# A change to a kernel

A Trainium2 kernel in raw Bass. Each change is traced through the code before it is run; then its result is given, and at the end why.

## The inputs

From the reference program:

~~~python
D_MODEL = 1024
BATCH = 1
SEQ = 256
DEPTH = 2
CHUNK = 64
NORM_EPS = 1e-6
A_HEAD_DIM = 64
A_WIDTH = D_MODEL // 2
A_HEADS = A_WIDTH // A_HEAD_DIM
A_DECAY_LORA = 64
A_ICLR_LORA = 64
A_VRES_LORA = 32
A_GATE_LORA = 128
A_GN_EPS = 64e-5
B_HEAD_DIM = 128
B_WIDTH = D_MODEL // 2
B_HEADS = B_WIDTH // B_HEAD_DIM
B_CONV = 4
EVEN_IN = 3 * A_WIDTH + 4 * B_WIDTH + 2 * B_HEADS
MIX_WIDTH = A_WIDTH + B_WIDTH
C_HEAD_DIM = 64
C_HEADS = D_MODEL // C_HEAD_DIM
C_WIDTH = C_HEADS * C_HEAD_DIM
C_WINDOW_CHUNKS = 8
C_MAX_REL = 256
D_FF = 4 * D_MODEL
PLE_DIM = 256
N_EVEN = (DEPTH + 1) // 2
N_ODD = DEPTH // 2
GRID_W = 64
CTX_LEN = 256
HEAD_DIM = 64
Q_BLOCK = 128
ROPE_THETA = 10000.0
EPS = 1e-6
MIX_HALF = D_MODEL // 2
NA_HEADS = MIX_HALF // HEAD_DIM
NA_WIN_R = 8
NA_WIN_C = 16
DA_VDIM = 2 * HEAD_DIM
DA_HEADS = MIX_HALF // DA_VDIM
GQA_Q_HEADS = MIX_HALF // HEAD_DIM
GQA_KV_HEADS = GQA_Q_HEADS // 4
HY_WIDTH = MIX_HALF
HY_EMB_DIM = 33
HY_FILTER_ORDER = 64
def setup_inputs(seed=0):
    out = dict(first_inputs(seed))
    for name, value in second_inputs(seed + 1).items():
        if name != "x":
            out[name + "_2"] = value
    return out
def setup_inputs(seed=0):
    import zlib
    import numpy as np
    out = dict(_drawn_inputs(seed))
    spreads = {}
    factors = {'rwkv_w1': 5.432,
     'rwkv_w2': 5.354,
     'rwkv_k_k': 3.618,
     'rwkv_ln_g': 2.963,
     'rwkv_ln_b': 6.437,
     'gdn_norm_g': 2.847,
     'attn_q_g': 8.0,
     'attn_k_g': 8.0,
     'ffn_conv_b_2': 8.0,
     'na_q_gain_2': 8.0,
     'na_k_gain_2': 8.0,
     'na_rpb_2': 200.0,
     'da_q_gain_2': 8.0,
     'da_k_gain_2': 8.0,
     'da_lambda_q1_2': 8.0,
     'da_lambda_k1_2': 6.979,
     'da_lambda_q2_2': 8.0,
     'da_lambda_k2_2': 8.0,
     'da_subln_gain_2': 6.721,
     'gqa_q_gain_2': 8.0,
     'gqa_k_gain_2': 8.0,
     'hy_conv_b_2': 5.446,
     'hy_freq_2': 8.0}
    for name, (base, spread) in spreads.items():
        noise = np.random.default_rng([zlib.crc32(name.encode()), seed]).standard_normal(out[name].shape)
        drawn = base * np.exp(spread * noise) if base else spread * noise
        out[name] = jnp.asarray(drawn.astype(out[name].dtype))
    for name, factor in factors.items():
        out[name] = (out[name] * factor).astype(out[name].dtype)
    return out
~~~

## The kernel

This version passes the check below. Parts that the changes do not touch are left out, as marked.

~~~python
from contextlib import ExitStack
import math
import numpy as np
import concourse.bass as bass
from concourse import mybir
ACT = mybir.ActivationFunctionType
ALU = mybir.AluOpType
AX = mybir.AxisListType
F32 = mybir.dt.float32
P = 128
D = 1024
KT = D // P
# ... lines 13 to 64 left out
def hyena_constants():
# ... lines 66 to 91 left out
    inv = np.concatenate([ire.reshape(2, P, n), iim.reshape(2, P, n), ilast[None]], 0).transpose(1, 0, 2)
    return (np.ascontiguousarray(np.concatenate([zt, dec], 1), np.float32),
# ... lines 94 to 102 stand in the diff
                + [(f"pproj{i}", 2048)] + [(f"pgate{i}.{h}", 4096) for h in range(2)])
    def ffn(i):
        return ([(f"cup{i}.{n}", 4096) for n in range(11)]
                + [(f"cdown{i}.{s}.{h}.{n}", 4096 if n < 2 else 3072) for s in range(2 - i) for n in range(3) for h in range(2)])
    plan += mlp(0) + [(f"qkv{i}", 4096) for i in range(6)] + [(f"aout{i}", 4096) for i in range(2)] + mlp(1)
    plan += [(f"win{i}", 4096) for i in (3, 4, 0, 1, 2, 5)] + [(f"wout{i}", 4096) for i in range(2)] + ffn(0)
    plan += [("hin1", 4096), ("hfilter", 3 * 64 + 1024), ("hin2", 4096), ("gq", 4096), ("gkv", 8 * 256), ("hin0", 4096)]
    plan += [(f"oout{i}", 4096) for i in range(2)] + ffn(1)
    return plan
COLS = {}
def column_plan():
    at, out = 0, {}
# ... lines 115 to 124 left out
    at, out = 0, {}
# ... lines 126 to 143 left out
    def one(self):
        self.n += self.by
        return self.by
    def wait_ge(self, sem, n):
        key = str(sem)
        if n > self.seen.get(key, 0):
            self.eng.wait_ge(sem, n)
            self.seen[key] = n
    def mark(self, *names):
        for name in names:
            self.marks[name] = (self.done, self.n)
def build(nc, T, out, counts):
    with ExitStack() as ctx:
# ... lines 157 to 160 left out
        tensor_done, scalar_done, vector_done = sem("tensor_done"), sem("scalar_done"), sem("vector_done")
# ... lines 162 to 173 left out
        HT = sb("HT", [P, KT, 512])
# ... lines 175 to 185 left out
        def K(name):
            a, n = KPLAN[name]
            return KC[:, a:a + n]
# ... lines 189 to 208 left out
        SM = small
# ... lines 210 to 213 left out
        def at(name):
            if name not in marks:
                unknown.add(name)
                return 0
            return marks[name][1]
# ... lines 219 to 222 left out
        def open_bank(name, b=None):
            if b is None:
                b = state["bank"] % 8
                state["bank"] += 1
            if state["last"][b]:
                reader, n = marks.get("read " + state["last"][b], (scalar_done, 0))
                pe.wait_ge(reader, n)
            state["last"][b] = name
            banks[name] = b
            return PS[b]
        def full(e, name):
            e.wait_ge(tensor_done, at(name))
            return PS[banks.get(name, 0)]
# ... lines 236 to 241 left out
        def mm(out_, lhsT, rhs, start, stop):
            return nc.tensor.matmul(out_, lhsT, rhs, start=start, stop=stop, skip_group_check=True)
# ... lines 244 to 246 left out
        def pe_feature_block(wname, label, tok=SEQ, kt=KT, tiles=4, act_of=None, m0=0, col=None, after=None):
# ... lines 248 to 265 left out
        def pe_token_blocks(wnames, kts, label, lhs, tiles=2):
# ... lines 267 to 283 left out
        def pe_token_pair(names, label, lhs, ready={}, between={}):
# ... lines 285 to 301 left out
        def pe_tile_block(wname, label, banks_of, tiles, ready, between={}):
# ... lines 303 to 326 left out
        def pe_seven(label, chunks, lhs, SA, TB, ready, bank=None, between={}):
# ... lines 328 to 361 left out
        def dve_left_sums(label, n, a, S, bufs=2):
# ... lines 363 to 375 left out
        def dve_right_sums(label, n, names, kt, TB):
# ... lines 377 to 383 left out
            T1, T2, T3, T4 = (TB[:, i, 0:hk, :] for i in range(4))
# ... lines 385 to 429 left out
        def pe_seven_rows(label, names, groups, S, T, act_of, n, seq=None, between={}):
# ... lines 431 to 471 left out
        def dve_row_sums(label, q, names, cols, S, which, prev=None):
# ... lines 473 to 490 left out
        def dve_token_sums(label, h0, h1, T, parts=(0, 1, 2, 3)):
# ... lines 492 to 558 left out
        def pe_turn(label, srcs, b=None):
# ... lines 560 to 564 left out
        def copy_out(e, label, dst, src=None):
            ps = full(e, label)
            s = ps[:, :] if src is None else src(ps)
            if e is act:
                nc.scalar.activation(dst, s, ACT.Copy).then_inc(e.done, e.one())
            else:
                nc.vector.tensor_copy(dst, s).then_inc(e.done, e.one())
            e.mark("read " + label)
# ... lines 573 to 577 left out
        ts = nc.vector.tensor_scalar
# ... lines 579 to 582 left out
        def act_turn_all(label, tiles):
            for t in tiles:
                for h in range(2):
                    n = f"{label} turned {t}.{h}"
                    ps = full(act, n)
                    activation(HT[:, 4 * h:4 * h + 4, t * P:(t + 1) * P], ps[:, :].rearrange("p (k c) -> p k c", k=4), ACT.Copy).then_inc(scalar_done, act.one())
# ... lines 589 to 602 left out
        def pe_head_norm(label, sq, n, which="head_ones"):
            pe.wait_ge(vector_done, at(label + " sq"))
            for i in range(n):
                ps = open_bank(f"{label} ss{i}")
                mm(ps[:, :], K(which), sq[:, i * 512:(i + 1) * 512], True, True).then_inc(tensor_done, pe.one())
                pe.mark(f"{label} ss{i}")
        def act_head_norm(label, sq, n, scale, eps="eps"):
            for i in range(n):
                ps = full(act, f"{label} ss{i}")
                activation(sq[:, i * 512:(i + 1) * 512], ps[:, :], ACT.Sqrt, bias=K(eps), scale=scale).then_inc(scalar_done, act.one())
# ... lines 613 to 615 left out
        def pe_pairs(label, steps, PB, between={}):
            n = len(steps)
            for i in range(n + 3):
# ... lines 619 to 644 left out
                if i >= 3 and steps[i - 3]["pv"]:
                    j = i - 3
                    u = steps[j]
                    pe.wait_ge(scalar_done, at(f"{label} pt out{j}.0"))
                    if not u["lam"]:
                        pe.wait_ge(vector_done, at(f"{label} pt out{j}.1"))
                    ps = open_bank(f"{label} o{j}", u["out_bank"])
                    for r, m, a, b, l, x, first, stop in u["pv"]:
                        last = mm(ps[r:r + m, a:b], l, x, first, stop)
# ... lines 654 to 660 stand in the diff
                if i < n:
                    u, st = steps[i], pair_stats(i)
# ... lines 663 to 665 left out
                    for s in range(2):
                        ps = full(act, f"{label} s{i}.{s}")
                        act.wait_ge(vector_done, at(f"{label} max{i}.{s}"))
                        for p, (a, b) in enumerate(u["parts"]):
                            c = s * np_ + p
                            src, sign = (PB[:, i % 3, s, a:b], -1.0) if u["added"] else (ps[:, a:b], 1.0)
                            activation(PB[:, i % 3, s, a:b], src, ACT.Exp, bias=st[:, c:c + 1], scale=sign,
                                       accum_out=st[:, 4 + c:5 + c]).then_inc(scalar_done, act.one())
# ... lines 674 to 678 left out
                if 2 <= i < n + 2:
                    j = i - 2
                    u = steps[j]
                    if u["free"] is not None:
                        act.wait_ge(tensor_done, at(f"{label} o{u['free']}"))
                    copy_out(act, f"{label} pt{j}.0", u["pt"][0], u["view"])
                    act.mark(f"{label} pt out{j}.0")
# ... lines 686 to 694 stand in the diff
                    for s in range(2):
                        ps = full(dve, f"{label} s{i}.{s}")
                        if u["added"]:
                            if i >= 3:
                                dve.wait_ge(tensor_done, at(f"{label} turned{i - 3}"))
                            for p, ((a, b), table) in enumerate(zip(u["parts"], u["added"][s])):
                                c = s * np_ + p
                                nc.vector.tensor_tensor_reduce(PB[:, i % 3, s, a:b], ps[:, a:b], table, -1.0, 3e38, ALU.add, ALU.min,
                                                               st[:, c:c + 1]).then_inc(vector_done, dve.one())
# ... lines 704 to 709 left out
                if 1 <= i < n + 1:
                    j = i - 1
                    u, st = steps[j], pair_stats(j)
                    np_ = len(u["parts"])
                    dve.wait_ge(scalar_done, at(f"{label} e{j}.1"))
                    nc.vector.reciprocal(st[:, 8:8 + 2 * np_], st[:, 4:4 + 2 * np_]).then_inc(vector_done, dve.one())
                    dve.wait_ge(vector_done, dve.n)
                    if u["lam"]:
                        stt(st[:, 12:12 + np_], st[:, 4:4 + np_], lam, st[:, 8 + np_:8 + 2 * np_], ALU.mult, ALU.mult).then_inc(vector_done, dve.one())
# ... lines 719 to 723 left out
                    else:
                        for s in range(2):
                            for p, (a, b) in enumerate(u["parts"]):
                                c = 8 + s * np_ + p
                                ts(PB[:, j % 3, s, a:b], PB[:, j % 3, s, a:b], st[:, c:c + 1], None, ALU.mult).then_inc(vector_done, dve.one())
                            dve.mark(f"{label} p{j}.{s}")
                if 2 <= i < n + 2 and not steps[i - 2]["lam"]:
                    j = i - 2
                    u = steps[j]
                    if u["free"] is not None:
                        dve.wait_ge(tensor_done, at(f"{label} o{u['free']}"))
                    copy_out(dve, f"{label} pt{j}.1", u["pt"][1], u["view"])
# ... lines 736 to 747 stand in the diff
                                                       sums[:, col:col + 1]).then_inc(vector_done, dve.one())
        ar = Arena()
        R, KF, VF, AV, KK, WI, WN, TMP = (ar.take(4, SEQ) for _ in range(8))
        YA, GA, YB = (ar.take(2, 512) for _ in range(3))
        base1 = ar.at
        VT, AT_, BT, KTM = (ar.take(2, 512) for _ in range(4))
        MRB, MRK = ar.take(16, P), ar.take(16, P)
        LT1, XI1, XT1 = ar.take(16, P), ar.take(16, P), ar.take(16, P)
        T1 = ar.take(6, 4, P)
# ... lines 757 to 763 left out
        JK0 = flat(MRB).rearrange("p (a b) -> p a b", a=2)
        LH = two(flat(MRK)[:, 512:1024])
        SHIFT = T1[:, 0:4, :, :].rearrange("p a c d -> p (a c d)").rearrange("p (k c) -> p k c", k=KT)
        MIXED = [flat(v).rearrange("p (k c) -> p k c", k=KT) for v in (LT1, XI1, XT1)]
# ... lines 768 to 774 stand in the diff
        PU = T1[:, 0:2].rearrange("p a c d -> p a (c d)")
        APT = TMP
        SAs, ST = flat(LT1)[:, 0:512], flat(LT1)[:, 512:768]
        SQ1 = flat(LT1)[:, 1024:2048].rearrange("p (t c) -> p t c", t=2)
        BON = SM[:, 16:32]
# ... lines 780 to 785 left out
        INVG = flat(AV)[:, 0:512]
# ... lines 787 to 795 left out
        BETA, GTt, GC = SM[:, 72:80], SM[:, 80:88], SM[:, 88:96]
        BEG, KDS, ZZ, ZN = SM[:, 96:104], SM[:, 104:112], SM[:, 112:120], SM[:, 120:128]
# ... lines 798 to 800 left out
        def b3(ap):
            return ap.rearrange("p (t h) -> p t h", t=2)
        def slot8(t, hd):
            return t * 8 + (hd % 2) * 4 + hd // 2
# ... lines 805 to 834 left out
        def dve_inverse_first(label, g, LT, XT, XI):
            s = slice(4 * g, 4 * g + 4)
            tt(XT[:, s, :], LT[:, s, :], rows(K("pair0"), 4), ALU.mult).then_inc(vector_done, dve.one())
            dve.wait_ge(vector_done, dve.n)
            tt(XT[:, s, :], XT[:, s, :], rows(K("ident"), 4), ALU.add).then_inc(vector_done, dve.one())
# ... lines 840 to 843 left out
        def dve_masked(label, k, g, masked, LT):
            if k > 1:
                dve.wait_ge(tensor_done, at(f"{label} {k - 1}.{g} LX"))
            tt(masked[g], LT[:, 4 * g:4 * g + 4, :], rows(K(f"pair{k}"), 4), ALU.mult).then_inc(vector_done, dve.one())
            dve.mark(f"{label} {k}.{g} masked")
# ... lines 849 to 858 left out
        def pe_ada(j, b=None):
            q = j % 12
            ps = open_bank(f"ada{j}", b)
            w = weight(f"ada{j // 12}.{q}").rearrange("p (k c) -> p k c", k=KT)
            for k in range(KT):
                r = 32 * (k % 4)
                last = mm(ps[r:r + 32, :], SCW[:, k, 22 - 2 * q:54 - 2 * q], w[:, k, :], k < 4, k >= 4)
            weight_used(last, f"ada{j // 12}.{q}")
            pe.mark(f"ada{j}")
        def dve_ada(j):
            ps = full(dve, f"ada{j}")
            if j % 12 == 0:
                if j:
                    dve.wait_ge(tensor_done, at(f"mod{j // 12 - 1}"))
                nc.vector.tensor_copy(ADR, ps[:, :]).then_inc(vector_done, dve.one())
            else:
                dve.wait_ge(vector_done, dve.n)
                tt(ADR, ADR, ps[:, :], ALU.add).then_inc(vector_done, dve.one())
            dve.mark(f"read ada{j}", f"ada row{j}")
        def pe_mod(i):
            pe.wait_ge(vector_done, at(f"ada row{12 * i + 11}"))
# ... lines 880 to 884 left out
        def dve_mod(i):
# ... lines 886 to 891 left out
            for m in (1, 4):
                c = MOD[:, i, 8 * m:8 * m + 8, :]
                ts(c, c, 1.0, None, ALU.add).then_inc(vector_done, dve.one())
            dve.wait_ge(vector_done, dve.n)
        def pe_lora_up():
            pe.wait_ge(scalar_done, at("lora hid"))
            w = weight("lora_out")[:, 0:1536].rearrange("p (k c) -> p k c", k=3)
            for h in range(2):
                ps = [open_bank(f"lora up{i}.{h}") for i in range(2)]
                for j in range(2):
                    m = 2 * h + j
                    for i in range(2):
                        r = slice(64 * i, 64 * i + 64)
                        last = mm(ps[i][:, j * SEQ:(j + 1) * SEQ], w[r, i, m * P:(m + 1) * P], LH[r, 0, :], True, True)
                last.then_inc(tensor_done, pe.one())
                pe.mark(f"lora up0.{h}", f"lora up1.{h}")
            for t in range(2):
                ps = open_bank(f"gate a{t}")
                mm(ps[:, :], LH[:, 1, t * P:(t + 1) * P], w[:, 2, :], True, True).then_inc(tensor_done, pe.one())
                pe.mark(f"gate a{t}")
            pe.mark("slot of lora_out")
            pe.wait_ge(scalar_done, at("kk sq"))
            ps = open_bank("kk ss")
            for g in range(4):
                last = mm(ps[32 * g:32 * g + 32, 0:SEQ], K("head_pick32"), SQK[:, g, :], True, True)
            last.then_inc(tensor_done, pe.one())
            pe.mark("kk ss")
        def pe_scores(n, a, b):
            for t in range(2):
                ps = [open_bank(f"{n}{2 * t + h}") for h in range(2)]
                for g in range(4):
                    for h in range(2):
                        r = slice(64 * h, 64 * h + 64)
                        last = mm(ps[h][:, g * P:(g + 1) * P], a[r, g, t * P:(t + 1) * P], b[r, g, t * P:(t + 1) * P], True, True)
                last.then_inc(tensor_done, pe.one())
                pe.mark(f"{n}{2 * t}", f"{n}{2 * t + 1}")
        def pe_half_block(wname, label, h, m0):
            if h == 0:
                state["block"] = weight(wname).rearrange("p (k c) -> p k c", k=KT)
            w = state["block"]
            name = f"{label}.{m0 // 2 + h}"
            ps = open_bank(name)
            for m in (2 * h, 2 * h + 1):
                for k in range(KT):
                    last = mm(ps[:, (m % 2) * SEQ:(m % 2 + 1) * SEQ], w[:, k, m * P:(m + 1) * P], HT[:, k, 0:SEQ], k == 0, k == KT - 1)
            if h:
                weight_used(last, wname)
            else:
                last.then_inc(tensor_done, pe.one())
            pe.mark(name)
# ... lines 942 to 952 left out
        def pe_bab():
            w = weight("bab")[:, 0:64].rearrange("p (k c) -> p k c", k=KT)
            ps = open_bank("ab")
            for t in range(2):
                for k in range(KT):
                    last = mm(ps[:, t * 8:t * 8 + 8], ht(k, t), w[:, k, :], k == 0, k == KT - 1)
            weight_used(last, "bab")
            pe.mark("ab")
# ... lines 961 to 976 left out
        def pe_decay():
            pe.wait_ge(vector_done, at("g wide"))
            ps = open_bank("gc")
            mm(ps[:, 0:8], K("upto"), GTt, True, True).then_inc(tensor_done, pe.one())
# ... lines 981 to 1049 left out
        def pe_bchunk_out(c):
# ... lines 1051 to 1060 left out
                last = mm(ps[r, h * P:(h + 1) * P], QK[r, t * 4 + h, r], VNb[r, h * P:(h + 1) * P], c == 0, True)
            last.then_inc(tensor_done, pe.one())
# ... lines 1063 to 1069 stand in the diff
            for k in range(KT):
                for i in range(2):
# ... lines 1072 to 1076 left out
            for k in range(KT):
                last = mm(ps[:, SEQ:512], w[:, k, P:SEQ], MIXED[2][:, k, :], k == 0, k == KT - 1)
# ... lines 1079 to 1086 stand in the diff
                for g in range(4):
                    r = slice(32 * g, 32 * g + 32)
                    last = mm(ps[g][:, 0:SEQ], K("head_sel")[r, :], INVK[r, :], True, True)
                last.then_inc(tensor_done, pe.one())
                pe.mark(*[f"kk wide{g}" for g in range(4)])
            pe_feature_block("rkv2", "raw v", after={0: spread_keys})
            pe.wait_ge(vector_done, at("tilde"))
            pe_scores("lt", AV, KK)
# ... lines 1095 to 1147 stand in the diff
                if t == 0:
                    for g in range(4):
                        pe.wait_ge(vector_done, at(f"rwkv 6.{g} X"))
                ps = open_bank(f"u{t}")
                for hd in range(8):
                    last = mm(ps[:, hd * 64:hd * 64 + 64], XT1[:, slot8(t, hd), :], LVT[:, t, hd * 64:hd * 64 + 64], True, True)
# ... lines 1154 to 1156 left out
                for hd in range(8):
                    g, r = hd // 2, 64 * (hd % 2)
                    last = mm(ps[r:r + 64, g * P:(g + 1) * P], AT_[:, t, hd * 64:hd * 64 + 64], XT1[:, slot8(t, hd), :], True, True)
# ... lines 1160 to 1201 left out
        def act_keep(n, i, dst, h):
            ps = full(act, f"raw {n}.{h}")
            for j in range(2):
                m = 2 * h + j
                activation(dst[:, m, :], ps[:, j * SEQ:(j + 1) * SEQ], ACT.Identity, scale=C("mu_keep", 4 * i + m)).then_inc(scalar_done, act.one())
            act.mark(f"kept {n}.{h}")
        def act_bq(j):
            ps = full(act, f"bq.{j}")
            for i in range(2):
                m = 2 * j + i
                activation(cv(m), ps[:, i * SEQ:(i + 1) * SEQ], ACT.Identity, scale=C("conv", 36 + m)).then_inc(scalar_done, act.one())
            act.mark(f"bq kept{j}")
        def act_mix():
            for h in range(2):
                act_keep("k", 1, KF, h)
            ps = full(act, "lora")
            activation(LH[64:P, 0, :], ps[64:P, 0:SEQ], ACT.Copy).then_inc(scalar_done, act.one())
            activation(LH[0:64, 0, :], ps[0:64, 0:SEQ], ACT.Tanh).then_inc(scalar_done, act.one())
            activation(LH[:, 1, :], ps[:, SEQ:512], ACT.Sigmoid).then_inc(scalar_done, act.one())
            act.mark("read lora", "lora hid")
# ... lines 1222 to 1229 stand in the diff
                    m = 2 * h + j
                    activation(TMP[:, m, :], ps[:, j * SEQ:(j + 1) * SEQ], ACT.Sigmoid, bias=C("w0", m)).then_inc(scalar_done, act.one())
                act.mark(f"read lora up0.{h}")
            act.mark("lora sig0")
            for h in range(2):
                ps = full(act, f"lora up1.{h}")
                for j in range(2):
                    m = 2 * h + j
                    activation(AV[:, m, :], ps[:, j * SEQ:(j + 1) * SEQ], ACT.Sigmoid, bias=C("a0", m)).then_inc(scalar_done, act.one())
                act.mark(f"read lora up1.{h}")
            act.mark("lora sig1")
            for t in range(2):
                copy_out(act, f"gate a{t}", GA[:, t, :])
# ... lines 1243 to 1248 stand in the diff
            activation(KK, KK, ACT.Exp, scale=-e).then_inc(scalar_done, act.one())
            act.wait_ge(scalar_done, act.n)
            activation(WI, WI, ACT.Exp, scale=-e).then_inc(scalar_done, act.one())
            act.mark("decays")
            for h in range(2):
                act_keep("v", 2, VF, h)
            for q in range(4):
                copy_out(act, f"lt{q}", LT1[:, 4 * q:4 * q + 4, :], lambda ps: k4(ps[:, :]))
            act.mark("lt out")
            for n, dst in (("at", AT_), ("bt", BT), ("kt", KTM), ("vt", VT)):
                for t in range(2):
# ... lines 1260 to 1269 stand in the diff
                for g in range(4):
# ... lines 1271 to 1277 stand in the diff
                    activation(SQ2, CVQK, ACT.Square).then_inc(scalar_done, act.one())
                    act.mark("bqk sq")
                if k == 4:
                    for t in range(2):
                        ps = full(act, f"gate b.{t}")
                        activation(GB[:, t, :], ps[:, :], ACT.Silu).then_inc(scalar_done, act.one())
                        act.mark(f"read gate b.{t}")
# ... lines 1285 to 1295 stand in the diff
                    act.wait_ge(vector_done, at("z"))
# ... lines 1297 to 1299 left out
                    activation(ZN, ZN, ACT.Ln, bias=K("one")).then_inc(scalar_done, act.one())
                    act.mark("softplus")
            for t in range(2):
                copy_out(act, f"betab{t}", BB[:, 4 * t:4 * t + 4, :], lambda ps: k4(ps[:, :]))
# ... lines 1304 to 1322 left out
            activation(SM[:, 48:64], SM[:, 32:48], ACT.Sqrt, bias=K("gn_eps"), scale=1.0 / 64).then_inc(scalar_done, act.one())
            act.mark("y root")
        def dve_mixed(n, i, dst, h):
            dve.wait_ge(scalar_done, at(f"kept {n}.{h}"))
            ps = PS[banks.get(f"raw {n}.{h}", 0)]
            for j in range(2):
                m = 2 * h + j
                stt(dst[:, m, 1:SEQ], ps[:, j * SEQ:(j + 1) * SEQ - 1], C("mu_proj", 4 * i + m), dst[:, m, 1:SEQ],
                    ALU.mult, ALU.add).then_inc(vector_done, dve.one())
            dve.mark(f"read raw {n}.{h}")
# ... lines 1333 to 1342 left out
        def dve_mask(n, dst, mask):
            for q in range(4):
                ps = full(dve, f"{n}{q}")
                tt(dst[:, 4 * q:4 * q + 4, :], k4(ps[:, :]), rows(K(mask), 4), ALU.mult).then_inc(vector_done, dve.one())
                dve.mark(f"read {n}{q}")
# ... lines 1348 to 1357 left out
        def dve_chunk_out(c):
            t, r = c // 2, slice(64 * (c % 2), 64 * (c % 2) + 64)
            if c < 3:
# ... lines 1361 to 1363 left out
                p3 = ps[:, 0:256].rearrange("p (g c) -> p g c", g=4)
                if c == 0:
                    tt(S3, p3, wl, ALU.mult).then_inc(vector_done, dve.one())
                else:
                    tt(S3, S3, p3, ALU.add).then_inc(vector_done, dve.one())
# ... lines 1369 to 1380 left out
        def dve_y_centre():
            dve.wait_ge(vector_done, dve.n)
            nc.vector.tensor_reduce(SM[:, 32:48], Y16, AX.X, ALU.add).then_inc(vector_done, dve.one())
            dve.wait_ge(vector_done, dve.n)
            ts(SM[:, 32:48], SM[:, 32:48], 1.0 / 64, None, ALU.mult).then_inc(vector_done, dve.one())
            dve.wait_ge(vector_done, dve.n)
            tt(Y16, Y16, bc(SM[:, 32:48], [P, 16, 64]), ALU.subtract).then_inc(vector_done, dve.one())
            dve.wait_ge(vector_done, dve.n)
        def dve_y_var():
            tt(Q16, Y16, Y16, ALU.mult).then_inc(vector_done, dve.one())
            dve.wait_ge(vector_done, dve.n)
            nc.vector.tensor_reduce(SM[:, 32:48], Q16, AX.X, ALU.add).then_inc(vector_done, dve.one())
            dve.wait_ge(vector_done, dve.n)
            dve.mark("y var")
        def dve_y_scale():
            dve.wait_ge(scalar_done, at("y root"))
            nc.vector.reciprocal(SM[:, 48:64], SM[:, 48:64]).then_inc(vector_done, dve.one())
            dve.wait_ge(vector_done, dve.n)
            tt(Y16, Y16, bc(SM[:, 48:64], [P, 16, 64]), ALU.mult).then_inc(vector_done, dve.one())
            tt(Q16, VT.rearrange("p t (h c) -> p (t h) c", h=8), bc(BON, [P, 16, 64]), ALU.mult).then_inc(vector_done, dve.one())
# ... lines 1401 to 1436 left out
        def dve_mix():
            dve.wait_ge(vector_done, dve.n)
            tt(SHIFT[:, :, 1:SEQ], HT[:, :, 0:SEQ - 1], HT[:, :, 1:SEQ], ALU.subtract).then_inc(vector_done, dve.one())
            ts(SHIFT[:, :, 0:1], HT[:, :, 0:1], -1.0, None, ALU.mult).then_inc(vector_done, dve.one())
# ... lines 1441 to 1445 left out
            for h in range(2):
                dve_mixed("k", 1, KF, h)
            dve.wait_ge(vector_done, dve.n)
            for g in range(4):
                ts(VN1[:, g, :], KF[:, g, :], C("k_k", g), None, ALU.mult).then_inc(vector_done, dve.one())
            dve.mark("vn")
            dve_mixed("r", 0, R, 0)
            dve.wait_ge(scalar_done, at("lora sig0"))
            dve.wait_ge(loaded["const"], at("const in"))
            for g in range(4):
                nc.vector.tensor_tensor_scan(WI[:, g, :], K("carry"), TMP[:, g, :], 0.0, ALU.mult, ALU.add).then_inc(vector_done, dve.one())
            dve.wait_ge(vector_done, dve.n)
# ... lines 1458 to 1464 stand in the diff
            dve.wait_ge(scalar_done, at("lora sig1"))
            for g in range(4):
# ... lines 1467 to 1472 stand in the diff
                dve.mark(f"read kk wide{g}")
            dve.wait_ge(scalar_done, at("decays"))
            dve.wait_ge(vector_done, dve.n)
            stt(KK, KK, -1.0, VN1, ALU.mult, ALU.mult).then_inc(vector_done, dve.one())
            tt(AV, AV, VN1, ALU.mult).then_inc(vector_done, dve.one())
            dve.wait_ge(vector_done, dve.n)
            for g in range(4):
                stt(TMP[:, g, :], R[:, g, :], C("r_k", g), KF[:, g, :], ALU.mult, ALU.mult).then_inc(vector_done, dve.one())
            tt(AV, AV, WN, ALU.mult).then_inc(vector_done, dve.one())
            dve.wait_ge(vector_done, dve.n)
            tt(KF, KF, WN, ALU.mult).then_inc(vector_done, dve.one())
            tt(R, R, WI, ALU.mult).then_inc(vector_done, dve.one())
            dve.mark("rkr", "tilde")
            for h in range(2):
                dve_mixed("v", 2, VF, h)
            dve.mark("v mixed")
# ... lines 1489 to 1508 stand in the diff
                    tt(b3(ZZ), b3(ZZ), rows(DTr, 2), ALU.add).then_inc(vector_done, dve.one())
                    dve.wait_ge(vector_done, dve.n)
                    stt(ZN, ZZ, -1.0, ZZ, ALU.mult, ALU.min).then_inc(vector_done, dve.one())
                    dve.mark("z")
                else:
                    dve.wait_ge(scalar_done, at("softplus"))
                    stt(ZZ, ZZ, 0.0, ZN, ALU.max, ALU.add).then_inc(vector_done, dve.one())
                    dve.wait_ge(vector_done, dve.n)
                    stt(b3(GTt), b3(ZZ), -1.0, rows(ALr, 2), ALU.mult, ALU.mult).then_inc(vector_done, dve.one())
                    dve.wait_ge(vector_done, dve.n)
                    nc.vector.tensor_copy(GW, bc(GTt, [P, 8, P])).then_inc(vector_done, dve.one())
                    nc.vector.tensor_copy(BW, bc(BETA, [P, 8, P])).then_inc(vector_done, dve.one())
# ... lines 1521 to 1544 stand in the diff
                    stt(cv(o + c), cv(o + c), gain, ps[:, a:a + SEQ], ALU.mult, ALU.mult).then_inc(vector_done, dve.one())
                dve.mark(f"read bqk wide{c}")
            dve.wait_ge(scalar_done, at("v silu"))
            dve.mark("bqk normed")
            dve_ada(8)
            dve_ada(9)
            dve.wait_ge(scalar_done, at("lv out"))
            for t in range(2):
                copy_out(dve, f"u{t}", PU[:, t, :])
                copy_out(dve, f"apt{t}", APT[:, :, t * P:(t + 1) * P], lambda ps: k4(ps[:, :]))
# ... lines 1555 to 1587 left out
            tt(BEG, BEG, BETA, ALU.mult).then_inc(vector_done, dve.one())
# ... lines 1589 to 1595 left out
            for k in range(1, 6):
# ... lines 1597 to 1616 left out
                if k == 1:
                    dve_mod(0)
                    tt(QK, QK, rows(K("upto"), 8), ALU.mult).then_inc(vector_done, dve.one())
                elif k == 2:
                    dve.wait_ge(scalar_done, at("kv out"))
                    tt(v8, v8, bc(BETA, [P, 8, P]), ALU.mult).then_inc(vector_done, dve.one())
# ... lines 1623 to 1709 left out
        def keep_and_square(label, dst, sq, view=None):
# ... lines 1711 to 1715 left out
        def dve_add(label, h, tiles, gate=None):
# ... lines 1717 to 1980 left out
        for g in range(8):
# ... lines 1982 to 1989 left out
            for a, b in ((0, SEQ), (P, SEQ)):
                for s in range(2):
                    hd = 2 * g + s
# ... lines 1993 to 2119 left out
        def dve_gate(i, s, j, before=None):
# ... lines 2121 to 2200 left out
        def dve_turned(label, t, scale, shift=None, parts=(0, 1)):
# ... lines 2202 to 2212 left out
        def act_turned(label, t, scale, shift, parts=(1,)):
            for h in parts:
                n = f"{label} turned {t}.{h}"
                ps = full(act, n)
                for k in range(4 * h, 4 * h + 4):
                    activation(HT[:, k, t * P:(t + 1) * P], ps[:, (k - 4 * h) * P:(k - 4 * h + 1) * P], ACT.Identity, bias=shift(t)[:, k:k + 1],
                               scale=scale(t)[:, k:k + 1]).then_inc(scalar_done, act.one())
# ... lines 2220 to 2290 left out
        def dve_ffn(i, S):
# ... lines 2292 to 2311 left out
            def conv(m, j):
                c, raw = cup_cv(i, j), cup_raw(i, j)[:, :, 0, :]
# ... lines 2314 to 2318 left out
            def gate(m, j, v):
# ... lines 2320 to 2402 left out
        for g in range(4):
            pt = PTN[g % 2]
            for c in range(3):
# ... lines 2406 to 2418 left out
                else:
                    u["pt"], u["view"] = [pt[:, s, 2:4, SEQ:512] for s in range(2)], lambda ps: ps[:, :].rearrange("p (a c) -> p a c", a=2)
                    for a, w in ((2, 512), (3, 512), (0, SEQ), (1, SEQ)):
                        for s in range(2):
                            hd = 2 * g + s
# ... lines 2424 to 2823 left out
        def act_odd():
            for t in (2, 3):
                act_rms("mod o", t, four(JK7[:, t % 2, :]))
            def hu_out(*banks_):
                for j in banks_:
                    ps = full(act, f"hu.{j}")
                    for i in range(2):
                        g = 2 * j + i
                        activation(UC[:, g, :], ps[:, i * SEQ:(i + 1) * SEQ], ACT.Identity, bias=C("hconv_b", g),
                                   scale=C("hconv_w", 12 + g)).then_inc(scalar_done, act.one())
# ... lines 2834 to 2870 left out
        def dve_odd():
# ... lines 2872 to 2876 left out
            def angle(j):
                ps = full(dve, f"filter mm{j}")
                ts(h, ps[0:64, 0:SEQ], C("hb", j)[0:64, :], C("hfreq")[0:64, :], ALU.add, ALU.mult).then_inc(vector_done, dve.one())
                dve.wait_ge(vector_done, dve.n)
                dve.mark(f"read filter mm{j}")
                ts(tmp, h, 1.0 / (2 * math.pi), ROUND, ALU.mult, ALU.add).then_inc(vector_done, dve.one())
                dve.wait_ge(vector_done, dve.n)
                ts(tmp, tmp, ROUND, None, ALU.subtract).then_inc(vector_done, dve.one())
# ... lines 2885 to 2889 left out
                ts(h, h, 3.1415925, -3.1415925, ALU.min, ALU.max).then_inc(vector_done, dve.one())
# ... lines 2891 to 2968 left out
            dve.wait_ge(scalar_done, at("gate out1.0.1"))
# ... lines 2970 to 2997 left out
        def _(pool):
# ... lines 2999 to 3004 left out
                return T["rowp"][0:1, a:a + c].broadcast_to([n, c])
            load("start", ALr, row("a_log"))
            load("start", DTr, row("dt"))
            group["start"].mark("start in", "rows 1c")
            e.wait_ge(tensor_done, at("ab"))
            for dst, n in ((LNG, "ln_g"), (LNB, "ln_b")):
                a, c = RPLAN[n]
                load("mix_rows", dst, T["rowp"][0:1, a:a + c].broadcast_to([P, c]).rearrange("p (a c) -> p a c", a=2))
            load("mix_rows", NG, row("gdn_g"))
# ... lines 3014 to 3074 left out
def lay_out(a):
# ... lines 3076 to 3082 left out
    def cols(prefix, w, at=0):
# ... lines 3084 to 3124 left out
    plan = weight_plan()
# ... lines 3126 to 3129 left out
    def col(v):
# ... lines 3131 to 3137 left out
    lam = [f[f"da_lambda_{n}_2"][0] for n in ("q1", "q2", "k1", "k2")]
# ... lines 3139 to 3152 left out
    for name, (at, n) in CPLAN.items():
# ... lines 3154 to 3179 left out
~~~

## The check

Each version is built for the chip and then run in the instruction-level simulator with its race detector on. The run must end, and the outputs must be finite and agree with the reference within bounds. A version can fail by a data race, a semaphore race, a deadlock, NaN or inf, wrong values, a read of memory that it has not written, or a refusal by the build. The simulator fills memory that was never written with NaN and refuses most reads of bytes that still belong to an earlier tile.

## Change 1, to the kernel above

~~~diff
--- before.py
+++ after.py
@@ -94,9 +94,9 @@
             np.ascontiguousarray(np.concatenate([fwd.reshape(P, -1), inv.reshape(P, -1)], 1), np.float32))
 def weight_plan():
     plan = []
-    plan += [("rkv1", 4096), ("rkv0", 4096), ("lora_in", 8 * 256), ("lora_out", 3 * 512), ("rkv2", 4096)]
+    plan += [("rkv1", 4096), ("lora_in", 8 * 256), ("rkv0", 4096), ("lora_out", 3 * 512), ("rkv2", 4096)]
     ada = [(f"ada{j // 12}.{j % 12}", 4096) for j in range(24)]
-    plan += [ada[0], ada[1], ("bqkv0", 4096), ada[2], ("bqkv1", 4096), ada[3], ("bqkv2", 4096), ada[4], ("bgate", 4096), ada[5], ("bab", 64)] + ada[6:]
+    plan += [ada[0], ada[1], ("bqkv0", 4096), ada[2], ("bqkv1", 4096), ada[3], ("bqkv2", 4096), ("bab", 64), ("bgate", 4096)] + ada[4:]
     plan += [(f"eout{i}", 4096) for i in range(2)]
     def mlp(i):
         return ([(f"up{i}.{n}", 4096) for n in range(8)] + [(f"down{i}.{h}.{n}", 4096) for n in range(4) for h in range(2)]
@@ -654,7 +654,7 @@
                     last.then_inc(tensor_done, pe.one())
                     pe.mark(f"{label} o{j}")
         def pair_stats(i):
-            return SM[:, 168 + 16 * (i % 4):184 + 16 * (i % 4)]
+            return SM[:, 168 + 16 * (i % 5):184 + 16 * (i % 5)]
         def act_pairs(label, steps, PB, between={}):
             n = len(steps)
             for i in range(n + 3):
@@ -686,9 +686,15 @@
                 if i >= 3 and steps[i - 3]["pv"] and not steps[i - 3]["lam"]:
                     u = steps[i - 3]
                     copy_out(act, f"{label} o{i - 3}", u["out"], lambda ps: ps[:, 0:u["out"].shape[-1]])
+                if i >= 3 and steps[i - 3]["lam"]:
+                    u, st = steps[i - 3], pair_stats(i - 3)
+                    ps = full(act, f"{label} o{i - 3}")
+                    for p, (o, col) in enumerate(u["out"]):
+                        activation(o, ps[:, p * P:(p + 1) * P], ACT.Copy, scale=st[:, 8 + p:9 + p]).then_inc(scalar_done, act.one())
+                    act.mark(f"read {label} o{i - 3}")
         def dve_pairs(label, steps, PB, lam=None, sums=None, junk=None, between={}):
             n = len(steps)
-            for i in range(n + 3):
+            for i in range(n + 4):
                 if i < n:
                     u, st = steps[i], pair_stats(i)
                     np_ = len(u["parts"])
@@ -736,12 +742,9 @@
                     dve.mark(f"{label} pt out{j}.1")
                 if i in between:
                     between[i]()
-                if i >= 3 and steps[i - 3]["lam"]:
-                    u, st = steps[i - 3], pair_stats(i - 3)
-                    ps = full(dve, f"{label} o{i - 3}")
-                    for p, (o, col) in enumerate(u["out"]):
-                        ts(o, ps[:, p * P:(p + 1) * P], st[:, 8 + p:9 + p], None, ALU.mult).then_inc(vector_done, dve.one())
-                    dve.mark(f"read {label} o{i - 3}")
+                if i >= 4 and steps[i - 4]["lam"]:
+                    u = steps[i - 4]
+                    dve.wait_ge(scalar_done, at(f"read {label} o{i - 4}"))
                     dve.wait_ge(vector_done, dve.n)
                     for p, (o, col) in enumerate(u["out"]):
                         nc.vector.tensor_tensor_reduce(junk[:, p * P:(p + 1) * P], o, o, 1.0, 0.0, ALU.mult, ALU.add,
@@ -768,7 +771,7 @@
         SQK, INVK = flat(MRK)[:, 1024:2048].rearrange("p (g c) -> p g c", g=4), flat(MRB)[:, 0:SEQ]
         VN1 = YA.rearrange("p t c -> p (t c)").rearrange("p (g c) -> p g c", g=4)
         LVT = flat(WN).rearrange("p (t c) -> p t c", t=2)
-        LAK = T1[:, 0:4, :, :].rearrange("p a c d -> p (a c) d")
+        LAK = MRK
         YA4 = flat(YA).rearrange("p (a c d) -> p a c d", a=2, c=4)
         MASKED1 = [T1[:, 0], T1[:, 1], YA4[:, 0], YA4[:, 1]]
         LX1 = [T1[:, 2 + g] for g in range(4)]
@@ -1063,7 +1066,6 @@
             pe.mark(f"ob{c}")
         def pe_mix():
             pe_feature_block("rkv1", "raw k")
-            pe_half_block("rkv0", "raw r", 0, 0)
             w = weight("lora_in")[:, 0:2048].rearrange("p (k c) -> p k c", k=KT)
             pe.wait_ge(vector_done, at("lora mixed1"))
             ps = open_bank("lora")
@@ -1079,8 +1081,9 @@
             last.then_inc(tensor_done, pe.one())
             pe.mark("lora", "slot of lora_in")
             pe.wait_ge(loaded["const"], at("const in"))
+            pe_half_block("rkv0", "raw r", 0, 0)
+            pe_lora_up()
             pe_half_block("rkv0", "raw r", 1, 0)
-            pe_lora_up()
             def spread_keys():
                 pe.wait_ge(vector_done, at("kk inv"))
                 ps = [open_bank(f"kk wide{g}") for g in range(4)]
@@ -1095,53 +1098,59 @@
             for n, src in (("at", KK), ("bt", AV), ("kt", KF)):
                 for t in range(2):
                     pe_turn(f"{n}{t}", [src[:, g, t * P:(t + 1) * P] for g in range(4)])
-            pe_scores("lak", KF, KK)
             pe.wait_ge(vector_done, at("v mixed"))
             for t in range(2):
                 pe_turn(f"vt{t}", [VF[:, g, t * P:(t + 1) * P] for g in range(4)])
             pe_ada(0)
             pe_ada(1)
             pe_half_block("bqkv0", "bq", 0, 0)
-            pe.wait_ge(vector_done, at("rkr"))
-            ps = open_bank("bonus")
-            for t in range(2):
-                for g in range(4):
-                    last = mm(ps[:, t * 8 + 2 * g:t * 8 + 2 * g + 2], TMP[:, g, t * P:(t + 1) * P], K("head_pick32")[:, 0:2], True, True)
-            last.then_inc(tensor_done, pe.one())
-            pe.mark("bonus")
-            pe.wait_ge(vector_done, at("lak ready"))
-            pe.wait_ge(scalar_done, at("vt out"))
-            for t in range(2):
-                ps = open_bank(f"lv{t}")
-                for hd in range(8):
-                    last = mm(ps[:, hd * 64:hd * 64 + 64], LAK[:, slot8(t, hd), :], VT[:, t, hd * 64:hd * 64 + 64], True, True)
+            def own_values():
+                pe.wait_ge(vector_done, at("lak ready"))
+                pe.wait_ge(scalar_done, at("vt out"))
+                for t in range(2):
+                    ps = open_bank(f"lv{t}")
+                    for hd in range(8):
+                        last = mm(ps[:, hd * 64:hd * 64 + 64], LAK[:, slot8(t, hd), :], VT[:, t, hd * 64:hd * 64 + 64], True, True)
+                    last.then_inc(tensor_done, pe.one())
+                    pe.mark(f"lv{t}")
+            def bonus():
+                pe.wait_ge(vector_done, at("rkr"))
+                ps = open_bank("bonus")
+                for t in range(2):
+                    for g in range(4):
+                        last = mm(ps[:, t * 8 + 2 * g:t * 8 + 2 * g + 2], TMP[:, g, t * P:(t + 1) * P], K("head_pick32")[:, 0:2], True, True)
                 last.then_inc(tensor_done, pe.one())
-                pe.mark(f"lv{t}")
-            pe_ada(2)
+                pe.mark("bonus")
             for k in range(1, 6):
                 for g in range(4):
                     pe_lx("rwkv", k, g, MASKED1, XI1)
                 if k < 4:
                     pe_half_block(f"bqkv{k - 1}", "bq", 1, 4 * (k - 1))
+                    if k == 1:
+                        pe_scores("lak", KF, KK)
+                    elif k == 2:
+                        own_values()
+                    else:
+                        bonus()
+                        pe_bab()
                 elif k == 4:
                     pe_bgate(1)
-                    pe_bab()
                     pe_bnorm_sum()
                 else:
                     pe_ada(7)
                     pe_bnorm_spread()
                 for g in range(4):
                     pe_xlx("rwkv", k, g, LX1, XT1)
-                if k == 1:
-                    pe_scores("mrb", AV, R)
-                elif k == 2:
-                    pe_scores("mrk", KF, R)
                 if k < 3:
+                    pe_ada(k + 1)
+                    pe_scores(*(("mrb", AV, R), ("mrk", KF, R))[k - 1])
                     pe_half_block(f"bqkv{k}", "bq", 0, 4 * k)
                 elif k == 3:
                     pe_bgate(0)
-                if k < 5:
-                    pe_ada(k + 2)
+                    pe_ada(4)
+                elif k == 4:
+                    pe_ada(5)
+                    pe_ada(6)
             pe_ada(8, banks["rwkv 5.0 XLXt"])
             pe_ada(9, banks["rwkv 5.1 XLXt"])
             for t in range(2):
@@ -1222,8 +1231,7 @@
             act.wait_ge(vector_done, at("vn"))
             activation(SQK, VN1, ACT.Square).then_inc(scalar_done, act.one())
             act.mark("kk sq")
-            for h in range(2):
-                act_keep("r", 0, R, h)
+            act_keep("r", 0, R, 0)
             for h in range(2):
                 ps = full(act, f"lora up0.{h}")
                 for j in range(2):
@@ -1243,6 +1251,7 @@
             ps = full(act, "kk ss")
             activation(INVK, ps[:, 0:SEQ], ACT.Sqrt, bias=K("eps")).then_inc(scalar_done, act.one())
             act.mark("read kk ss", "kk root")
+            act_keep("r", 0, R, 1)
             act.wait_ge(vector_done, at("cw"))
             e = math.exp(-0.5)
             activation(WN, WI, ACT.Exp, scale=e).then_inc(scalar_done, act.one())
@@ -1260,10 +1269,6 @@
                     copy_out(act, f"{n}{t}", dst[:, t, :])
                 act.mark(n + " out")
             act_bq(0)
-            copy_out(act, "bonus", BON, lambda ps: ps[:, 0:16])
-            for t in range(2):
-                copy_out(act, f"lv{t}", LVT[:, t, :])
-            act.mark("lv out")
             for k in range(1, 6):
                 if 1 < k < 4:
                     act_bq(2 * k - 2)
@@ -1271,7 +1276,17 @@
                     act_lx("rwkv", k, g, LX1)
                 if k < 4:
                     act_bq(2 * k - 1)
+                if k == 2:
+                    for t in range(2):
+                        copy_out(act, f"lv{t}", LVT[:, t, :])
+                    act.mark("lv out")
                 if k == 3:
+                    copy_out(act, "bonus", BON, lambda ps: ps[:, 0:16])
+                    ps = full(act, "ab")
+                    p3 = ps[:, 0:16].rearrange("p (t c) -> p t c", t=2)
+                    activation(b3(BETA), p3[:, :, 0:4], ACT.Sigmoid).then_inc(scalar_done, act.one())
+                    activation(b3(ZZ), p3[:, :, 4:8], ACT.Copy).then_inc(scalar_done, act.one())
+                    act.mark("read ab", "ab out")
                     act.wait_ge(vector_done, at("conv3"))
                     activation(CVQK, CVQK, ACT.Silu).then_inc(scalar_done, act.one())
                     act.wait_ge(scalar_done, act.n)
@@ -1285,11 +1300,6 @@
                     act.wait_ge(vector_done, at("conv5"))
                     activation(CVV, CVV, ACT.Silu).then_inc(scalar_done, act.one())
                     act.mark("v silu")
-                    ps = full(act, "ab")
-                    p3 = ps[:, 0:16].rearrange("p (t c) -> p t c", t=2)
-                    activation(b3(BETA), p3[:, :, 0:4], ACT.Sigmoid).then_inc(scalar_done, act.one())
-                    activation(b3(ZZ), p3[:, :, 4:8], ACT.Copy).then_inc(scalar_done, act.one())
-                    act.mark("read ab", "ab out")
                     ps = full(act, "bqk ss")
                     activation(INVG, ps[:, :], ACT.Sqrt, bias=K("eps")).then_inc(scalar_done, act.one())
                     act.mark("read bqk ss", "bqk root")
@@ -1458,7 +1468,6 @@
             tt(KK, WI, TMP, ALU.subtract).then_inc(vector_done, dve.one())
             dve.wait_ge(vector_done, dve.n)
             dve.mark("cw")
-            dve_mixed("r", 0, R, 1)
             dve.wait_ge(scalar_done, at("kk root"))
             nc.vector.reciprocal(INVK, INVK).then_inc(vector_done, dve.one())
             dve.mark("kk inv")
@@ -1467,6 +1476,7 @@
                 ts(TMP[:, g, :], AV[:, g, :], 1.0, C("k_a", g), ALU.subtract, ALU.mult).then_inc(vector_done, dve.one())
             dve.wait_ge(vector_done, dve.n)
             stt(KF, TMP, 1.0, KF, ALU.add, ALU.mult).then_inc(vector_done, dve.one())
+            dve_mixed("r", 0, R, 1)
             for g in range(4):
                 ps = full(dve, f"kk wide{g}")
                 tt(VN1[:, g, :], VN1[:, g, :], ps[:, 0:SEQ], ALU.mult).then_inc(vector_done, dve.one())
@@ -1489,20 +1499,21 @@
             dve.wait_ge(scalar_done, at("lt out"))
             for g in range(4):
                 dve_inverse_first("rwkv", g, LT1, XT1, XI1)
-            dve_mask("lak", LAK, "before")
-            dve.mark("lak ready")
+                dve_masked("rwkv", 1, g, MASKED1, LT1)
             dve_ada(0)
             dve_ada(1)
             dve_conv(0)
-            dve.wait_ge(tensor_done, at("lv1"))
-            for g in range(4):
-                dve_masked("rwkv", 1, g, MASKED1, LT1)
-            dve_ada(2)
             for k in range(1, 6):
                 if 1 < k < 4:
                     dve_conv(2 * k - 2)
+                if k < 5:
+                    for g in range(4):
+                        dve_masked("rwkv", k + 1, g, MASKED1, LT1)
                 if k < 4:
                     dve_conv(2 * k - 1)
+                    if k == 1:
+                        dve_mask("lak", LAK, "before")
+                        dve.mark("lak ready")
                 elif k == 4:
                     dve.wait_ge(scalar_done, at("ab out"))
                     dve.wait_ge(loaded["start"], at("rows 1c"))
@@ -1521,24 +1532,24 @@
                     dve.mark("g wide")
                 if k == 5:
                     dve_ada(7)
-                if k < 5:
-                    for g in range(4):
-                        dve_masked("rwkv", k + 1, g, MASKED1, LT1)
                 for g in range(4):
                     dve_grow("rwkv", k, g, XI1, XT1)
+                if k < 3:
+                    dve_ada(k + 1)
                 if k < 5:
                     for g in range(4):
                         dve_flip("rwkv", k, g, XI1, XT1)
-                if k == 1:
-                    dve_mask("mrb", MRB, "upto")
-                elif k == 2:
-                    dve_mask("mrk", MRK, "upto")
+                if k < 3:
+                    dve_mask(*(("mrb", MRB, "upto"), ("mrk", MRK, "upto"))[k - 1])
                 if k == 4:
                     dve.wait_ge(scalar_done, at("bqk root"))
                     nc.vector.reciprocal(INVG, INVG).then_inc(vector_done, dve.one())
                     dve.mark("bqk inv")
-                if k < 5:
-                    dve_ada(k + 2)
+                if k == 3:
+                    dve_ada(4)
+                elif k == 4:
+                    dve_ada(5)
+                    dve_ada(6)
             for c in range(4):
                 ps = full(dve, f"bqk wide{c}")
                 for o, gain, a in ((0, P ** -0.5, 0), (4, 1.0, SEQ)):
~~~

### Trace

1. Hunks in order.
- `weight_plan`: `lora_in` moves before `rkv0`; `bab` moves before `bgate`; ada4 onward follow bgate.
- `pair_stats`: ring of 5, top column 168+80 = 248 of SM.
- `act_pairs`: ScalarE scales lam outputs from PSUM. `dve_pairs`: `range(n + 4)`, sums one step later.
- `LAK = MRK`, formerly T1[0:4].
- `pe_mix`, `act_mix`, `dve_mix`: raw r.1 goes after the lora work. Lak scores, lv, bonus and ada2 move into the k loop; bab and ada3..5 change place within it. `dve_masked` runs ahead of `dve_grow`, the `lv1` wait goes, and ab is read at k=3.

2. Weight order against PE order. PE calls `weight` for rkv1, lora_in, rkv0 (h=0), lora_out, rkv2, ada0, ada1, bqkv0. k=1 takes ada2, bqkv1; k=2 takes ada3, bqkv2; k=3 takes bab, bgate, ada4; k=4 takes ada5, ada6; k=5 takes ada7. The plan lists the same order. rkv0's second half uses `state["block"]`, which `pe_lora_up` does not set. The slot code is left out, but one block held over one other load already occurred with lora_in.

3. Pair stats. Does the fifth slot stay inside SM and off other columns? The allocation of `small` is left out, as is most use above 232, so this remains unproved. In time: DVE's reciprocal of step j+5 (iteration j+6) rewrites st[8..] of slot j%5. DVE waited on `read o{j}` at iteration j+4, so ScalarE has read it.

4. The new ScalarE read of `st[:, 8 + p:9 + p]` has no direct wait on vector_done. DVE writes it by `reciprocal` in iteration j+1, before the product that forms P. PE's transposes need P, ScalarE's copies need the transposes, and `full(act, o{j})` waits on PE after that. The chain orders it. A per-partition scale pointer and a PSUM input are legal on ScalarE, and the Copy function is already in use; a builder rule on Copy with a pointer scale is not shown.

5. Loop bounds. With i up to n+3, the new block reads `steps[i - 4]`, at most n-1. The other blocks shown are bounded by `i < n`, `i < n + 1` or `i < n + 2`. ScalarE keeps n+3, with i-3 at most n-1. `open_bank` takes the reader semaphore from marks, so `read o` on scalar_done is followed correctly. DVE waits for that same mark before reading `o`. Earlier readers of the bytes of `o` are in left-out lines.

6. Raw r.1. The PE sequence is raw k.0=0, k.1=1, lora=2, r.0=3, lora up=4..7, gate a=8,9, kk ss=10, r.1=11, v.0=12, kk wide=13..16. Bank reuse: 8 waits on DVE reading k.0, 10 on ScalarE reading lora, 11 on DVE reading r.0. ScalarE goes kk sq, keep r.0, lora sigmoids, gates, kk ss, keep r.1, then waits `cw`. DVE reaches `cw`, kk inv and KF before it waits for kept r.1. There is no cycle. R's later use follows `dve.wait_ge(vector_done, dve.n)` after the kk-wide loop.

7. LAK in MRK. MRK held LH and SQK. PE reads both in `pe_lora_up`, before the lak scores, and `full(dve, "lak...")` waits on the scores, so those reads are complete. PE reads LAK in `own_values` at k=2 after `lak ready`. `dve_mask("mrk", MRK...)` waits on mrk scores, issued after lv; matmuls complete in program order per the Trainium skill's TensorE page. The overwrite is ordered.

8. T1 and YA without the `lv1` wait. `dve_masked(1)` writes T1[0], T1[1] and YA. SHIFT was DVE's own earlier data, with several waits since. VN1's ScalarE reader is kk sq, which precedes `lt out`. LX1 in T1[2..5] no longer meets LAK. For k+1, `dve_masked` waits `LX` of k, so PE has finished reading the mask. Level 6 is never requested: k=4 produces level 5.

9. Banks in the loop. `pe_xlx` is left out; XLXt is taken as one bank per group, since four slots fill 512 columns. Numbers: ada0=2, ada1=3, bq.0=4; k=1: LX 5..8, bq.1=9, lak 10..13, XLX 14..17, ada2=18, mrb 19..22, bq.2=23.
- 12 waits for conv(0), before the loop. 17 waits for conv(1), which needs ScalarE's bq.1 and LX only. 18 waits for the lak0 mask, after conv(1) and before grow.
- k=2: LX 24..27, bq.3=28, lv 29,30, XLX 31..34, ada3=35, mrk 36..39, bq.4=40. 27 waits on the mrb mask at the end of DVE k=1; 31 on conv(2); 36 on conv(3); 37, 38 on ScalarE's lv copies. None needs later PE work.
- k=3: LX 41..44, bq.5=45, bonus=46, ab=47, XLX 48..51, gate b.0=52, ada4=53. 48 waits conv(4), 53 waits conv(5).
- k=4: LX 54..57 wait for bonus, ab and grows. ScalarE reads bonus and ab before it waits on conv3. XLX 60 waits for gate b.0, read after LX of k=4.

10. If flip read a PSUM bank opened ahead of grow's, would ada between them lock? `dve_flip` is left out. It stops at k=4, and only XLXt is named at k=5, which fits a flip from XI1 in SBUF. Nothing printed makes a cycle.

11. Late lv. ScalarE writes LVT (WN) at k=2. PE's lv waited for `lak ready`, which follows DVE's last WN read in `tilde`. PE reads LVT in u with no direct wait. XLX of k=3 waits for ScalarE's LX copies, which come later on scalar_done than `lv out`, and u follows on PE. Bonus reads TMP at k=3, and APT overwrites TMP only after PE's apt, so it is ordered.

12. Lak scores now read KF and KK after `act_bq(0)` has started writing `cv`. Does `cv` lie on KK? KF is still read by mrk at k=2 in the old order, so it was not reused early, but KK's last PE reader was the old lak scores. The placement of `cv` is left out, so a hit cannot be established.

13. Pool waits `at("ab")` before loading LNG and LNB. That point moves from k=4 to k=3. Scores, lv and bonus all still precede ab on PE. The placement of LNG is left out. BETA and ZZ are written earlier, and DVE still waits `ab out` at k=4.

14. Weighing. Every printed dependency closes. The riskiest new access is LAK over MRK, closed by `full` on mrk and PE order after lv. The open points are the placement of `cv`, the width of SM and the earlier users of `o`, with no failure visible in print. The forecast is a pass.

Verdict before the run: it passes the check (chance of passing: 76 in 100).

### Result

The version failed with a data race.

~~~text
RaceCondition: Single-core race (core 0)
READ(HT) without proper synchronization with prior op WRITE(HT) that updates loaded_mix_rows to 16, but this READ only waited on loaded_mix_rows >= 0. The prior op is SDMA packets on SWDGE queue 0 (qPoolDynamic) engines 0,1,2,3,4,5,6,7,8,9,10,11,12,13,14,15 (#2 on engine 0).
Prior Instruction I-374 :  PL DMACopy wait:S[tensor_done]>=68 out=[dt.float32@HT_set:[[4096, 128], [512, 2], [1, 256]]] in=[dt.float32@in_rowp_set:[[0, 128], [256, 2], [1, 256]]] queue=qPoolDynamic mode=Copy oob_is_err=True cce_op=AluOpType.bypass single_packet=False ant_dge_precooked=False  update:S[loaded_mix_rows]+=16
Current Instruction I-1037 :  PE Matmult wait:S[slot_loaded1]>=80 out=[dt.float32@bank4_set:[[512, 128], [1, 512]]] in=[dt.float32@ring_set+4096:[[12288, 128], [1, 512]], dt.float32@HT_set:[[4096, 128], [1, 128]]] start_tensor_calc=True stop_tensor_calc=False tile_size=(128, 128) tile_position=(0, 0) 
~~~

## Trying a fix

The Pool DMA I-374 waits only for `tensor_done` >= 68, then writes `HT` in two runs of 256 columns, raising `loaded_mix_rows` to 16. The PE matmul I-1037 reads `HT` as a 128-column stationary operand against 512 ring columns, into bank 4. By the trace's numbering gate b.0 is 52, hence bank 4; it is likely `pe_bgate(0)`, whose body is left out. Pool waits on `at("ab")` before the rows. The old order was gate b.0, gate b.1, ab, so ab closed the reads of `HT`. Moving `pe_bab()` to k=3 puts both gates after it. Step 13 saw the wait move but counted only work before ab. The wait must cover gate b.1, the last of these reads. Moving it keeps the early ab; making PE wait for the rows would read overwritten tokens.

~~~diff
--- before.py
+++ after.py
@@ -3018,5 +3018,5 @@
             load("start", DTr, row("dt"))
             group["start"].mark("start in", "rows 1c")
-            e.wait_ge(tensor_done, at("ab"))
+            e.wait_ge(tensor_done, at("gate b.1"))
             for dst, n in ((LNG, "ln_g"), (LNB, "ln_b")):
                 a, c = RPLAN[n]
~~~

PE issues all bqkv halves, ab and gate b.0 before gate b.1, so one higher count on `tensor_done` covers every token read of `HT` there. ScalarE already asks for the name `gate b.1` through `full`, so the mark exists. Pool is released about where it was before the change, and gate b.1 needs no row of this group, so no cycle appears. The risk left is a later fault hidden by this one, chiefly the fifth stats slot in `SM` or an earlier user of `o`. Chance of passing: 82 in 100.

The patched version passed the check.

The run confirms that waiting for `gate b.1` clears the race on `HT`, and that the build, the values and the other orders hold in the simulator; the patched version was not run on a chip. The patch cures the fault. Ab stays early and only the Pool load starts later. That the racing matmul belongs to `pe_bgate(0)` is inferred from bank 4 and the order of the calls, since the body of `pe_bgate` is left out. The single line was the only hunk tried.

## Why change 1 failed

The rule that decides the case: bytes of `HT` may be overwritten only after a wait that covers every reader of the old data. It follows from the engines running apart, with semaphores as the only order between Pool's load and PE. Before the change, ab came after both gate blocks on PE, and matmuls complete in program order (the Trainium skill's TensorE page), so a wait for its mark covered both gate blocks.

A chip could be harmed too: the load may land before or during the gate matmuls and feed them norm gains in place of activations. The damage itself was not run.

The trace in hindsight. Step 13 went wrong. It stood at the right line and said "Scores, lv and bonus all still precede ab on PE. The placement of LNG is left out." It listed what still comes before "ab" and never what had moved behind it.

The printed code gave the clue. The matmuls of `pe_bab` read only `ht(k, t)` and the weight block, so a Pool wait on "ab" ahead of the loads into `LNG`, `LNB` and `NG` suggests that these rows may lie in `HT`, as the message confirms for the load that it names.

Step 2 wrote down "bab, bgate, ada4" and step 9 counted ab=47 before gate b.0=52, so the reversal was on the page. Step 14 then said "Every printed dependency closes" and left `LNG` out of its open points. The open points that it did name, `cv`, `SM` and the earlier users of `o`, brought no failure in the run of the patched version.

To carry over. When a block whose mark another queue waits on is moved earlier, list the blocks that used to precede it and now follow it. Then ask which buffer the wait was guarding for them, since one mark can stand for the last of several readers.
